# A change to a kernel

A Trainium2 kernel in Tile. Each change is traced through the code before it is run; then its result is given, and at the end why.

## The inputs

From the reference program:

~~~python
D_MODEL = 1024
BATCH = 1
SEQ = 512
DEPTH = 1
DEC_BATCH = 8
DEC_SEQ = 4
PAST_LEN = 256
PAGE_SIZE = 128
D_CONV = 512
CONV_WIDTH = 3
N_HEADS = 8
HEAD_DIM = 64
D_ATTN = N_HEADS * HEAD_DIM
Q_BLOCK = 128
N_GROUPS = 4
EXPERTS_PER_GROUP = 4
N_EXPERTS = N_GROUPS * EXPERTS_PER_GROUP
TOP_K = 2
D_EXPERT = 512
LN_EPS = 1e-5
DEEPNORM_ALPHA = (2 * DEPTH) ** 0.25
DEEPNORM_BETA = (8 * DEPTH) ** -0.25
N_IN = 3 * D_CONV + 3 * D_ATTN + N_HEADS + 2 * D_MODEL
SPLIT_POINTS = (D_CONV, 2 * D_CONV, 3 * D_CONV,
                3 * D_CONV + D_ATTN, 3 * D_CONV + 2 * D_ATTN, 3 * D_CONV + 3 * D_ATTN,
                3 * D_CONV + 3 * D_ATTN + N_HEADS, 3 * D_CONV + 3 * D_ATTN + N_HEADS + D_MODEL)
kernel_name = 'hybrid_conv_fox_hmoe_decode_step'
_drawn_inputs = setup_inputs
def setup_inputs(seed: int = 0) -> dict:
    key = jax.random.key(seed)
    ks = jax.random.split(key, 24)
    n_pages = PAST_LEN // PAGE_SIZE
    n_used = DEC_BATCH * n_pages
    n_pool = n_used + (n_used + 3) // 4
    f32 = jnp.float32
    nrm = lambda k, shape, s: jax.random.normal(k, shape, f32) * s
    page_table = jax.random.permutation(ks[0], n_pool)[:n_used].reshape(DEC_BATCH, n_pages).astype(jnp.int32)
    return {
        'x_prompt': nrm(ks[1], (BATCH, SEQ, D_MODEL), 1.0),
        'x_sample': nrm(ks[2], (DEC_BATCH, DEC_SEQ, D_MODEL), 1.0),
        'cache_k': nrm(ks[3], (DEPTH, n_pool, PAGE_SIZE, N_HEADS, HEAD_DIM), 1.0),
        'cache_v': nrm(ks[4], (DEPTH, n_pool, PAGE_SIZE, N_HEADS, HEAD_DIM), 1.0),
        'cache_logf': jax.nn.log_sigmoid(3.0 + nrm(ks[5], (DEPTH, n_pool, PAGE_SIZE, N_HEADS), 1.0)),
        'state_conv': nrm(ks[6], (DEPTH, DEC_BATCH, CONV_WIDTH - 1, D_CONV), 0.5),
        'page_table': page_table,
        'w_in': nrm(ks[7], (DEPTH, D_MODEL, N_IN), D_MODEL ** -0.5),
        'b_f': 3.0 + nrm(ks[8], (DEPTH, N_HEADS), 0.5),
        'conv_w': nrm(ks[9], (DEPTH, CONV_WIDTH, D_CONV), 0.5),
        'w_conv_out': nrm(ks[10], (DEPTH, D_CONV, D_MODEL), D_CONV ** -0.5),
        'w_attn_out': nrm(ks[11], (DEPTH, D_ATTN, D_MODEL), D_ATTN ** -0.5),
        'w_o': nrm(ks[12], (DEPTH, D_MODEL, D_MODEL), DEEPNORM_BETA * D_MODEL ** -0.5),
        'ln1_g': 1.0 + nrm(ks[13], (DEPTH, D_MODEL), 0.05),
        'ln1_b': nrm(ks[14], (DEPTH, D_MODEL), 0.02),
        'w_group': nrm(ks[15], (DEPTH, D_MODEL, N_GROUPS), D_MODEL ** -0.5),
        'w_router': nrm(ks[16], (DEPTH, D_MODEL, N_EXPERTS), D_MODEL ** -0.5),
        'w1': nrm(ks[17], (DEPTH, N_EXPERTS, D_MODEL, D_EXPERT), D_MODEL ** -0.5),
        'w3': nrm(ks[18], (DEPTH, N_EXPERTS, D_MODEL, D_EXPERT), D_MODEL ** -0.5),
        'w2': nrm(ks[19], (DEPTH, N_EXPERTS, D_EXPERT, D_MODEL), DEEPNORM_BETA * D_EXPERT ** -0.5),
        'ln2_g': 1.0 + nrm(ks[20], (DEPTH, D_MODEL), 0.05),
        'ln2_b': nrm(ks[21], (DEPTH, D_MODEL), 0.02),
    }
def setup_inputs(seed=0):
    import zlib
    import numpy as np
    out = dict(_drawn_inputs(seed))
    spreads = {}
    factors = {'cache_logf': 4.753, 'ln2_b': 2.755}
    for name, (base, spread) in spreads.items():
        noise = np.random.default_rng([zlib.crc32(name.encode()), seed]).standard_normal(out[name].shape)
        drawn = base * np.exp(spread * noise) if base else spread * noise
        out[name] = __import__('jax').numpy.asarray(drawn.astype(out[name].dtype))
    for name, factor in factors.items():
        out[name] = (out[name] * factor).astype(out[name].dtype)
    return out
~~~

## The kernel

This version passes the check below. Parts that the changes do not touch are left out, as marked.

~~~python
from contextlib import ExitStack
import concourse.bass as bass
import concourse.tile as tile
from concourse import mybir
from concourse._compat import with_exitstack
from concourse.masks import make_identity
import concourse._compat as _compat
def _quiet(msg, *args, **kwargs):
    kwargs.pop("level", None)
_compat.warn_once_per_call_stack = _quiet
_compat.log.warn_once_per_call_stack = _quiet
F32 = mybir.dt.float32
# ... lines 13 to 20 left out
D = 1024
NPR = 512
NSM = 32
T = NPR + NSM
HT = T // 2
NT = 5
# ... lines 27 to 39 left out
NRB = 2
NPRE = 6
UN0 = 2
SB = 3
NE0 = 2
TAIL = """add01 mean0- square0- add11 mean1- square1- add20 add21 mean2- square2- inverse0- factor0p norm_pool0-
gain1- inverse1- copy30 copy31 factor1p gain_pool0- gain2- mean3- square3- factor2v offset2- out2s offset_pool0-
copy40 copy41 gain3- mean4- scale1- square4- factor3v offset3- out0s out3s
offset_pool1- out1a gain4- factor4v offset_half40 offset_half41"""
WB = 4
KC = 2
ORDER = (4, 0, 1, 2, 3)
RING = ["pre"] * NPRE + ["rawb"] * NRB + ["raw"] * 2 + ["half"] * 6
LAG = 2
MID = 4
FIRST = (1, 2, 3, 0, 4)
WARM = 8
HOLDO = 0
WS = 1
XF = 3
VCUT = (0, 2, 5, 8)
RV = (0,)
QK0 = 5
QK1 = 4
WX = 1
WU = 1
# ... lines 66 to 73 stand in the diff
ZPE = (3, 4)
AHEAD = 5
THR0 = 16
YB = 2
NXG = 3
VW = 260
LATE = (15, 16, 17)
ACTU = (13, 14)
C_XC, C_BG, C_CG, C_Q, C_K, C_V, C_FG, C_GA, C_GB = 0, 512, 1024, 1536, 2048, 2560, 3072, 3080, 4104
@with_exitstack
def layer_kernel(ctx: ExitStack, tc: tile.TileContext, i_, o_):
    nc = tc.nc
    mm = nc.tensor.matmul
    x_p = i_["x_prompt"].rearrange("a s d -> (a s) d")
    x_s = i_["x_sample"].rearrange("a s d -> (a s) d")
    ck_rows = i_["cache_k"].rearrange("l n p h d -> (l n p) (h d)")
# ... lines 90 to 114 left out
    def rows_of(t):
        return 128 if t < 4 else NSM
    x1d = tc.dram_tile([T, D], F32, name="x1d")
    acc = tc.dram_tile([T, D], F32, name="acc")
    cdr = tc.dram_tile([NH, NPR], F32, name="cdr")
    const = ctx.enter_context(tc.tile_pool(name="const", bufs=1))
    base_p = ctx.enter_context(tc.tile_pool(name="basep", bufs=1))
    psum = ctx.enter_context(tc.tile_pool(name="psum", bufs=1, space=PSUM))
    ph1 = ExitStack()
    p1 = ph1.enter_context(tc.tile_pool(name="p1", bufs=1))
# ... lines 125 to 130 left out
    def ps_mm(name):
        return psum.tile([128, 2, 512], F32, name=name, tag="mm", bufs=2)
    def ps_s(name):
        return psum.tile([128, 512], F32, name=name, tag="s", bufs=2)
    def ps_t(name):
        return psum.tile([128, 4, 128], F32, name=name, tag="t", bufs=1)
    def ps_o(name):
        return psum.tile([128, 4, 128], F32, name=name, tag="o", bufs=1)
    def split(src, shape, name, eng=None, rnd=None):
        h = base_p.tile(shape, F32R, name=name + "h", tag="wh", bufs=WB)
        l = base_p.tile(shape, F32R, name=name + "l", tag="wl", bufs=WB)
        if rnd:
            rnd.tensor_copy(h, src)
        else:
            nc.scalar.activation(h, src, AF.Copy)
        (eng or nc.vector).tensor_sub(l, src, h.bitcast(F32))
        return h, l
    def mm3(out, ah, al, bh, bl, first, last):
        mm(out, al, bh, start=first, stop=False)
        mm(out, ah, bl, start=False, stop=False)
        return mm(out, ah, bh, start=False, stop=last)
    onesb = const.tile([128, 128], BF, name="onesb")
    nc.vector.memset(onesb, 1.0)
    wake = ps_s("wake")
    for a in range(WARM):
        mm(wake, onesb, onesb.unsqueeze(1).to_broadcast([128, 4, 128]), start=True, stop=True)
    ident = const.tile([128, 128], F32, name="ident")
    make_identity(nc, ident)
    def f8(name, dt=F32, shape=None):
        return p1.tile(shape or [128, 4, T], dt, name=name, tag="f8", bufs=5)
    def raw_tile(name, w=256):
        return base_p.tile([128, 8, w], F32, name=name, tag="raw", bufs=2)
    def raw_in(c0, name, w=256):
        r = raw_tile(name, w)
        raw_ins.append(nc.sync.dma_start(r, w_in[:, :, c0:c0 + w]))
        return r
    raw_ins = []
    xa = [f8(f"xa{a}", shape=[128, 2, D]) for a in range(3)]
    def x_in(t):
        n = rows_of(t)
        nc.sync.dma_start(xa[t // 2][:n, t % 2], x_p[t * 128:(t + 1) * 128, :] if t < 4 else x_s)
    x_in(0)
    rv = [raw_tile("wv0", VW)]
    for a in range(2):
        nc.sync.dma_start(rv[0][:, 4 * a:4 * a + 4], w_in[:, 4 * a:4 * a + 4, C_V:C_V + VW])
# ... lines 176 to 179 left out
    rv.append(raw_in(C_V + VW, "wv1", VW))
    bfb = pa.tile([128, NH], F32, name="bfb")
    nc.gpsimd.dma_start(bfb, i_["b_f"].to_broadcast([128, NH]))
    cw = p1.tile([128, 3, 4], F32, name="cw")
    nc.gpsimd.dma_start(cw, i_["conv_w"].rearrange("l j (f p) -> p (l j) f", p=128),
                        allow_slow_non_contiguous=True)
    st_sb = p1.tile([16, 512], F32, name="st_sb", tag="stsb")
    nc.gpsimd.dma_start(st_sb, st_rows)
    ptb = pa.tile([128, 16], I32, name="ptb")
    nc.gpsimd.dma_start(ptb, ptab.rearrange("n j -> (n j)").unsqueeze(0).to_broadcast([128, 16]))
# ... lines 190 to 214 left out
    smp = pa.tile([128, 8, NSM], F32, name="smp")
    sel = const.tile([128, NSM], F32, name="sel")
    halves = [(0, slice(0, HT)), (1, slice(HT, T))]
    def sample_rows(name, smp, w_of, n, part):
        pm = ps_mm(name)
# ... lines 220 to 225 left out
        mm(pm[:NSM, 1, :n], sel, part[:, :n], start=True, stop=True)
        return pm[:NSM, 1, :n]
# ... lines 228 to 232 left out
    for un in range(2):
        hl = []
        cuts = VCUT if un == 0 else (0, 3, 6, 8)
        for a, b in zip(cuts, cuts[1:]):
            with ExitStack() as st:
                if un or a:
                    for i in x0[1::2]:
                        st.enter_context(tc.issue_after(i.ins))
                hl.append(split(rv[un][:, a:b], [128, b - a, VW], "wv",
# ... lines 242 to 245 left out
        for t in (range(NT) if un == 0 else (4, 0, 1, 2, 3)):
            n = rows_of(t)
            if (un, t) == (0, 1):
                with tc.issue_after(xs[1][-1].ins):
                    nc.vector.tensor_reduce(sel, ident.rearrange("p (c j) -> p j c", c=4), axis=AX, op=ALU.add)
            if un == 0 and t + 1 < NT and t:
                xs.append(x_feat(t + 1))
                x0 = xs[min(t + 1, XW)]
            if t < 4:
                pm = ps_mm("pv")
                ts = slice(t * 128, t * 128 + n)
                for k in range(8):
                    if (un, t, k) == (0, 0, XF):
                        xs.append(x_feat(1))
# ... lines 260 to 271 left out
    nc.gpsimd.dma_start(vs_o, v[:NSM, 4])
# ... lines 273 to 282 left out
    if WX:
        with tc.issue_after(ln_done.ins):
# ... lines 285 to 292 left out
    nc.gpsimd.dma_start(fs_o, lft[:NSM, 4])
    held = ExitStack()
    held.enter_context(tc.issue_after(xs[CW][-1].ins))
# ... lines 296 to 300 left out
    nc.gpsimd.affine_select(upto, ones[:, :128], pattern=[[1, 128]], compare_op=ALU.is_ge, fill=0.0,
                            base=0, channel_multiplier=-1)
    upto4 = pa.tile([NSM, NSM], F32, name="upto4")
    nc.gpsimd.affine_select(upto4.rearrange("p (n q) -> p n q", q=4),
                            upto[:NSM, :NSM].rearrange("p (n q) -> p n q", q=4), pattern=[[-4, 8], [0, 4]],
                            compare_op=ALU.is_ge, fill=0.0, base=0, channel_multiplier=1)
    cmask = pa.tile([128, 128], BF, name="cmask")
    nc.gpsimd.memset(cmask, 0.0)
    nc.gpsimd.affine_select(cmask, cmask, pattern=[[-1, 128]], compare_op=ALU.is_ge, fill=-BIG,
                            base=0, channel_multiplier=1)
    later = pa.tile([128, 128], F32, name="later")
    nc.gpsimd.affine_select(later, ones[:, :128], pattern=[[-1, 128]], compare_op=ALU.is_gt, fill=0.0,
                            base=0, channel_multiplier=1)
    before = const.tile([128, 128], BF, name="before")
    nc.gpsimd.affine_select(before, ones[:, :128], pattern=[[1, 128]], compare_op=ALU.is_gt, fill=0.0,
                            base=0, channel_multiplier=-1)
    rsel = pa.tile([NH, 4, NH, 4], F32, name="rsel")
    nc.gpsimd.affine_select(rsel, ones[:NH, :128].rearrange("p (a b c) -> p a b c", a=4, b=NH),
                            pattern=[[0, 4], [1, NH], [0, 4]], compare_op=ALU.is_equal, fill=0.0,
                            base=0, channel_multiplier=-1)
    prow = const.tile([128, 1], I32, name="prow")
    nc.gpsimd.iota(prow, pattern=[[0, 1]], base=0, channel_multiplier=1)
    pcol = const.tile([128, 1], F32, name="pcol")
    nc.vector.tensor_copy(pcol, prow)
    slot = const.tile([128, CAP], BF, name="slot")
    nc.gpsimd.iota(slot, pattern=[[1, CAP]], base=1, channel_multiplier=0,
# ... lines 327 to 332 left out
    coln = p1.tile([128, 2, 8, 4], F32, name="coln", tag="trc", bufs=2)
    nc.gpsimd.iota(coln[:, 0], pattern=[[1, 8], [0, 4]], base=0, channel_multiplier=0,
                   allow_small_or_imprecise_dtypes=True)
    nc.gpsimd.iota(coln[:, 1], pattern=[[0, 8], [1, 4]], base=0, channel_multiplier=0,
                   allow_small_or_imprecise_dtypes=True)
    smask = pa.tile([128, 2, 32], BF, name="smask")
    for g in range(2):
        a = p1.tile([128, 32], F32, name="sma", tag="tra", bufs=2)
        b = p1.tile([128, 32], F32, name="smb", tag="trb", bufs=2)
# ... lines 342 to 351 left out
    def page(rows, x, slot_):
        nc.gpsimd.indirect_dma_start(out=pages[slot_ // 4][:, slot_ % 4], out_offset=None, in_=rows,
# ... lines 354 to 356 left out
    def proj_steps(wh, wl, box, name="pj"):
        pm = ps_mm(name)
# ... lines 359 to 365 left out
        box.append(pm[:, :, :HT])
# ... lines 367 to 384 left out
    stT = p1.tile([128, 4, 16], F32, name="stT")
    ych, ycl = f8("ych", F32R), f8("ycl", F32R)
    ctl = p1.tile([128, 4, 2 + 16], F32, name="ctl")
    def conv_steps():
        for un in range(2):
# ... lines 390 to 393 left out
            for c in range(2):
# ... lines 395 to 397 left out
                cg = p1.tile([128, T], F32, name="cg", tag="tra", bufs=2)
# ... lines 399 to 403 left out
                U = p1.tile([128, 2 + NPR + 48], F32, name="U", tag="trb", bufs=2)
                Us = U[:, 2 + NPR:].rearrange("p (n r) -> p n r", r=6)
# ... lines 406 to 408 left out
                nc.vector.tensor_mul(U[:, 2 + HT:2 + NPR], cg[:, HT:NPR], pm[:, 1, :NPR - HT])
                nc.vector.tensor_mul(Us[:, :, 2:6], cg[:, NPR:].rearrange("p (n q) -> p n q", q=4),
                                     pm[:, 1, NPR - HT:].rearrange("p (n q) -> p n q", q=4))
                V = p1.tile([128, T], F32, name="V", tag="trc", bufs=2)
                Vs = V[:, NPR:].rearrange("p (n q) -> p n q", q=4)
                nc.vector.tensor_scalar(V[:, :NPR], U[:, 0:NPR], cw[:, 0, f:f + 1], None, op0=ALU.mult)
                nc.vector.tensor_scalar(Vs, Us[:, :, 0:4], cw[:, 0, f:f + 1], None, op0=ALU.mult)
                for j in (1, 2):
                    nc.vector.scalar_tensor_tensor(V[:, :NPR], U[:, j:j + NPR], cw[:, j, f:f + 1], V[:, :NPR],
# ... lines 418 to 420 left out
                nc.vector.tensor_copy(ctl[:, f, 0:2], U[:, NPR:NPR + 2])
                nc.vector.tensor_copy(ctl[:, f, 2:].rearrange("p (n r) -> p n r", r=2), Us[:, :, 4:6])
                vs.append(V)
# ... lines 424 to 444 left out
    for t in range(3):
        mm(cpv[:, (t + 1) * NH:32], ones[:, :128], lft[:, t].unsqueeze(1).to_broadcast([128, 3 - t, NH]),
# ... lines 447 to 449 left out
    esb = pa.tile([NH, NSM], F32, name="esb")
    cpo = ps_o("cpo").rearrange("p a b -> p (a b)")
    mm(cpo[:NH, :NSM], lft[:NSM, 4], upto4, start=True, stop=True)
    nc.vector.tensor_copy(esb, cpo[:NH, :NSM])
    es = esb.rearrange("p (n q) -> p n q", q=4)
    nege = pa.tile([NH, NSM], F32, name="nege")
# ... lines 456 to 464 left out
    cc = p1.tile([NH, NPR], F32, name="cc", tag="stsb")
# ... lines 466 to 475 left out
    def scores(pr, i):
        if i == 0:
            ckbs[pr] = pa.tile([128, 2, NPR], F32, name="ckb", tag="ckb", bufs=2)
            for hh in range(2):
                nc.gpsimd.dma_start(ckbs[pr][:, hh], cdr[2 * pr + hh:2 * pr + hh + 1, :].to_broadcast([128, NPR]))
        if i == 1:
            h_ = base_p.tile([128, 2, NPR], F32R, name="qkh", tag="wh", bufs=WB)
            l_ = base_p.tile([128, 2, NPR], F32R, name="qkl", tag="wl", bufs=WB)
            for a, src in enumerate((qT, kT)):
                nc.scalar.activation(h_[:, a], src[:, pr, :NPR], AF.Copy)
                nc.vector.tensor_sub(l_[:, a], src[:, pr, :NPR], h_[:, a].bitcast(F32))
# ... lines 487 to 490 left out
        for hh in range(2):
            rs = slice(64 * hh, 64 * hh + 64)
            S = ps_s("S")
# ... lines 494 to 510 left out
            out.append(pp)
# ... lines 512 to 515 left out
    def weights_t(i, pp):
        ptp = ps_mm("ptp")
        for hh in range(2):
            for j in range(i + 1):
                nc.tensor.transpose(ptp[:, hh, j * 128:(j + 1) * 128], pp[hh][:, j * 128:(j + 1) * 128], ident)
        pt = pa.tile([128, 2, 512], F32, name="at_pt", tag="at_pt", bufs=2)
        n = 128 * (i + 1)
        nc.scalar.activation(pt[:, :, :n], ptp[:, :, :n], AF.Copy)
        return pt
    def values(pr, i, pt):
        po = (ps_t if i % 2 else ps_o)("po")[:, 0]
        for j in range(i + 1):
            for hh in range(2):
                h = 2 * pr + hh
                mm(po[64 * hh:64 * hh + 64], v[:, j, h * HD:(h + 1) * HD], pt[:, hh, j * 128:(j + 1) * 128],
                   start=j == 0, stop=j == i, skip_group_check=True)
        nc.scalar.activation(OT[:, pr, i * 128:(i + 1) * 128], po, AF.Copy)
    jobs = [(pr, i) for pr in range(4) for i in range(4)]
    pp = scores(*jobs[0])
    for x, (pr, i) in enumerate(jobs):
        if x == 13:
            lg = pa.tile([16, PG, NH], F32, name="lg", tag="ckb", bufs=2)
            nc.gpsimd.indirect_dma_start(out=lg.rearrange("p a b -> p (a b)"), out_offset=None, in_=cf_rows,
                                         in_offset=bass.IndirectOffsetOnAxis(ap=pt16[:, 0:1], axis=0))
        run(rest, 1)
        nxt = scores(*jobs[x + 1]) if x + 1 < len(jobs) else None
        pt = weights_t(i, pp)
        run(rest, 1)
        values(pr, i, pt)
        pp = nxt
    lps = ps_t("lps")
    lpv = lps.rearrange("p a b -> p (a b)")[:, :128].rearrange("p (h x) -> p h x", h=NH)
    for h in range(NH):
        nc.tensor.transpose(lpv[:, h], lg[:, :, h], ident[:16, :16])
    lt = pa.tile([128, 16, NH], F32, name="lt", tag="lt")
    nc.vector.tensor_copy(lt.rearrange("p x h -> p h x"), lpv)
    run(rest, 1)
    dps = ps_o("dps")
    lt0, lt1 = (lt[:, 8 * j:8 * j + 8].rearrange("p x h -> p (x h)") for j in range(2))
    mm(dps[:, 0, 64:], later, lt1, start=True, stop=True)
    mm(dps[:, 0, :64], later, lt0, start=True, stop=False)
    mm(dps[:, 0, :64], ones[:, :128], lt1, start=False, stop=True)
    dd = pa.tile([128, 2, 64], F32, name="dd", tag="dd")
    nc.vector.tensor_copy(dd, dps[:, 0].rearrange("p (a b) -> p a b", a=2))
    for g in range(2):
        tg = NPR + 16 * g
# ... lines 562 to 570 left out
        for n in range(4):
            nc.vector.tensor_mul(eqr[:, n], rsel[:, n],
                                 es[:, 4 * g + n:4 * g + n + 1, :].to_broadcast([NH, NH, 4]))
        eqf = eqr.rearrange("p a b c -> p (a b c)")
        dde = pa.tile([128, 2, 32, 4], F32, name="dde", tag="dde")
        for j in range(2):
            nc.vector.tensor_copy(dde[:, j], dd[:, j, 32 * g:32 * g + 32].unsqueeze(2).to_broadcast([128, 32, 4]))
        run(rest, 2)
        S = ps_s("Ss")
        mm(S[:, 256:288], eqf, ones[:NH, :32], start=True, stop=False)
        mm(S[:, 256:288], rsel.rearrange("p a b c -> p (a b c)"), nege, start=False, stop=False)
        for pr in range(4):
            mm(S[:, 256:288], qbd[:, pr].rearrange("p a b -> p (a b)"), kT[:, pr, NPR:], start=False, stop=False)
# ... lines 584 to 611 left out
        nc.tensor.transpose(ptp[:NSM, 2], pp[:, 256:288], ident)
        pt = pa.tile([128, 3, 128], F32, name="spt", tag="at_pt", bufs=2)
        nc.vector.tensor_copy(pt[:, :2], ptp[:, :2])
        nc.vector.tensor_copy(pt[:NSM, 2], ptp[:NSM, 2])
# ... lines 616 to 624 left out
        mm(po, pt[:NSM, 2], v[:NSM, 4], start=False, stop=True, skip_group_check=True)
# ... lines 626 to 653 left out
    cpo = p1.tile([2, 512], F32, name="cpo", tag="tra", bufs=2)
# ... lines 655 to 659 left out
    cso = p1.tile([16, 512], F32, name="cso", tag="tra", bufs=2)
# ... lines 661 to 675 left out
    def raw_load(src, name):
# ... lines 677 to 686 left out
        if ring["n"] in LATE:
            with tc.issue_after(first.ins):
                ld = nc.gpsimd.dma_start(r, src)
        elif ring["n"] in ACTU:
            with tc.issue_after(last_x1.ins):
                ld = nc.sync.dma_start(r, src)
        else:
            with ExitStack() as st:
                if ring["n"] > NPRE:
                    st.enter_context(tc.issue_after(x_load.ins))
                ld = nc.sync.dma_start(r, src)
        loads.append(ld)
        if ring["n"] > THR0:
            tc.add_manual_dep(ld.ins, loads[-1 - AHEAD].ins.name,
# ... lines 701 to 705 left out
    def branch(w_out, c_gate, sh, sl, first):
        late = []
        def output(f, e, wh, wl, c):
            m = mix[f // 4][:, f % 4]
            py = ps_mm("py")
# ... lines 711 to 719 left out
        for un in range(4):
# ... lines 721 to 723 left out
            if len(ring["e"]) < NPRE and (un >= UN0 or not first):
                with tc.issue_after(raw_ins[-1].ins):
                    ring["e"].append(raw_load(units[len(ring["e"])], "we"))
            for c in range(2):
# ... lines 728 to 730 left out
                e = p1.tile([128, T], F32, name="sg", tag=("tra", "trb", "trc")[f % 3], bufs=2)
# ... lines 732 to 735 left out
                late.append((f, e, wh, wl, c))
# ... lines 737 to 742 left out
    for f in range(4):
        with ExitStack() as st:
            if HOLDO:
                st.enter_context(tc.issue_after(ko_last.ins))
                st.enter_context(tc.issue_after(cso_last.ins))
# ... lines 748 to 758 left out
    p2 = ctx.enter_context(tc.tile_pool(name="p2", bufs=1))
    msm = p2.tile([128, 8, NSM], F32, name="msm", tag="soh", bufs=2)
    for a in range(2):
        nc.vector.tensor_copy(msm[:, 4 * a:4 * a + 4], mix[a][:, :, NPR:])
    rbig = halves_of("rbig", [128, 2, D])
    xgs = []
    for b in range(NXG):
        xgs.append(p2.tile([128, D], F32, name=f"xg{b}"))
# ... lines 767 to 771 left out
    x_load = nc.sync.dma_start(rsm[:NSM], x_s)
    def lnw(i, w):
        for a, nm_ in enumerate((f"ln{i}_g", f"ln{i}_b")):
            nc.sync.dma_start(w[a], i_[nm_].to_broadcast([128, D]))
# ... lines 776 to 778 left out
    for a in range(2):
        nc.gpsimd.tensor_mul(wr3[:, a, :, :NR], wrr,
                             gb[:, a].unsqueeze(2).to_broadcast([128, 8, NR]))
# ... lines 782 to 784 left out
    def bc(ap, k):
        return ap.unsqueeze(len(ap.shape)).to_broadcast(list(ap.shape) + [k])
# ... lines 787 to 789 left out
    nc.vector.tensor_copy(tokc[:, :, 0], pcol.to_broadcast([128, NT]))
# ... lines 791 to 795 left out
    nc.gpsimd.affine_select(thr, thr, pattern=[[-1, 4], [1, 4]], compare_op=ALU.is_ge, fill=-2.0e-38,
                            base=0, channel_multiplier=0)
# ... lines 798 to 804 left out
        nc.vector.bn_aggr(m[:, 0:2], stt[:n, t])
        i = nc.vector.tensor_scalar(m[:, 2:3], m[:, 1:2], EPS, None, op0=ALU.add)
        nc.scalar.activation(m[:, 2:3], m[:, 2:3], AF.Sqrt)
        nc.vector.reciprocal(m[:, 3:4], m[:, 2:3])
        return m, i
    warm = p2.tile([128, 1], F32, name="warm")
    nc.vector.memset(warm, 1.0)
    def warm_sqrt():
        nc.scalar.activation(warm, warm, AF.Sqrt)
    warm_sqrt()
    lgt = small("lgt", [NT, NR])
    rank = small("rank", [NT, NR])
    goh = small("goh", [NT, NG])
    asb = small("asb", [NT, NG, EG], BF)
    lpart = p2.tile([128, NT, 128], F32, name="lpart", tag="xgl", bufs=1)
    for a in (lgt, rank, goh, asb):
        nc.gpsimd.memset(a, 0.0)
    pps = ps_s("pps")
    sums_last = []
    def parts_of(x, n, cm=None):
        t = order[x]
        m = rows_of(t)
        pp = (ps_t if x % 2 == 0 else ps_o)("zT")
        for k in range(4):
            nc.tensor.transpose(pp[:, k, :m], res[t][:m, (4 * n + k) * 128:(4 * n + k + 1) * 128], ident[:m, :m])
        zT = p2.tile([128, 4, 128], F32, name="zT", tag=("hh", "hl")[x % 2], bufs=1)
        nc.scalar.activation(zT[:, :, :m], pp[:, :, :m], AF.Copy)
        pl = ps_s("pl")
        for k in range(4):
            mm(pl[32 * k:32 * k + 32, :m], wr3[:, 0, 4 * n + k], zT[:, k, :m], start=True, stop=True,
               skip_group_check=True)
        if n == 0:
            nc.vector.tensor_copy(lpart[:, x, :m], pl[:, :m])
            return
        sums_last.append(nc.vector.tensor_add(lpart[:, x, :m], lpart[:, x, :m], pl[:, :m]))
        mm(pl[:m, 256:256 + NR], lpart[:, x, :m], sel[:, :NR], start=True, stop=True)
        sc = mvs[:m, t]
        lg_ = lgt[:m, x]
        nc.vector.scalar_tensor_tensor(lg_, pl[:m, 256:256 + NR], sc[:, 3:4], cm[:m], op0=ALU.mult, op1=ALU.add)
        dv = p2.tile([128, 5, 4, 4], F32, name="dv", tag="dv", bufs=2)
        l5 = lg_.rearrange("p (r j) -> p r j", j=4)
        nc.vector.tensor_sub(dv[:m], l5.unsqueeze(2).to_broadcast([m, 5, 4, 4]),
                             l5.unsqueeze(3).to_broadcast([m, 5, 4, 4]))
        nc.vector.tensor_tensor(dv[:m], dv[:m], thr[:m].unsqueeze(1).to_broadcast([m, 5, 4, 4]), op=ALU.is_gt)
        nc.vector.tensor_reduce(rank[:m, x].rearrange("p (r i) -> p r i", i=4), dv[:m], axis=AX, op=ALU.add)
        nc.vector.tensor_single_scalar(goh[:m, x], rank[:m, x, :NG], 0.0, op=ALU.is_equal)
        nc.vector.scalar_tensor_tensor(asb[:m, x], rank[:m, x, NG:].rearrange("p (g e) -> p g e", g=NG), 1.0,
                                       goh[:m, x].unsqueeze(2).to_broadcast([m, NG, EG]),
                                       op0=ALU.is_le, op1=ALU.mult)
        if x < NT - 1:
            mm(pps[:, (x + 1) * NE:NT * NE],
               onesb, asb[:, x].rearrange("p g e -> p (g e)").unsqueeze(1).to_broadcast([128, NT - 1 - x, NE]),
               start=x == 0, stop=False, skip_group_check=True)
    copies = []
    def ln1_out(x):
        t = order[x]
        m = rows_of(t)
        sc = mvs[:m, t]
        x1 = p2.tile([128, D], F32, name="x1", tag="y", bufs=YB)
        if x < NT - 1:
            nc.scalar.activation(x1[:m], res[t][:m], AF.Identity, bias=sc[:, 4:5], scale=sc[:, 3:4])
            nc.vector.tensor_mul(x1[:m], x1[:m], ln_g[:m])
            nc.gpsimd.tensor_add(x1[:m], x1[:m], ln_b[:m])
        else:
            for a in range(2):
                cs = slice(512 * a, 512 * a + 512)
                with tc.issue_after((cm_last if a else agg_last).ins):
                    nc.vector.scalar_tensor_tensor(x1[:m, cs], res[t][:m, cs], sc[:, 0:1], ln_g[:m, cs],
                                                   op0=ALU.subtract, op1=ALU.mult)
                if a == 0:
                    nc.scalar.activation(x1[:m, cs], x1[:m, cs], AF.Copy, scale=sc[:, 3:4])
                    nc.gpsimd.tensor_add(x1[:m, cs], x1[:m, cs], ln_b[:m, cs])
                else:
                    with tc.issue_after(sums_last[-1].ins):
                        nc.vector.scalar_tensor_tensor(x1[:m, cs], x1[:m, cs], sc[:, 3:4], ln_b[:m, cs],
                                                       op0=ALU.mult, op1=ALU.add)
        q = {"s": nc.sync, "a": nc.scalar, "g": nc.gpsimd}
        rows = slice(t * 128, t * 128 + m)
        w = q[X1Q[x]].dma_start(x1d[rows, :], x1[:m])
        if x >= AQ0:
            copies.append(lambda: q[ACQ[x]].dma_start(acc[rows, :], x1[:m]))
        else:
            q[ACQ[x]].dma_start(acc[rows, :], x1[:m])
        return w
    todo = []
    for n in range(2):
        cs = slice(n * 512, (n + 1) * 512)
        hl = []
        for a in range(2):
            raw = raw_o[2 * n + a]
            for b in range(2):
                hl.append(split(raw[:, 2 * b:2 * b + 2], [128, 2, 512], "wo"))
        for x in (FIRST if n == 0 else range(NT)):
            t = order[x]
            if (n, x) == (0, 3):
                ones2 = p2.tile([128, 128], F32, name="ones2", tag="soh", bufs=2)
                nc.gpsimd.memset(ones2, 1.0)
                wsum = p2.tile([128, 2, 32], F32, name="wsum", tag="dv", bufs=2)
                nc.vector.tensor_reduce(wsum, wr3.rearrange("p a k j -> p a j k"), axis=AX, op=ALU.add)
                pcb = ps_s("pcb")
                mm(pcb[:, :64], ones2, wsum.rearrange("p a j -> p (a j)"), start=True, stop=True)
                nc.vector.tensor_copy(cb.rearrange("p a j -> p (a j)"), pcb[:, :64])
            m = rows_of(t)
            if t < 4:
                pm = ps_mm("po")
# ... lines 910 to 922 left out
                sc, agg_last = ln_scale(m, t)
                cm = p2.tile([128, NR], F32, name="cm", tag="cm", bufs=2)
                nc.vector.scalar_tensor_tensor(sc[:, 4:5], sc[:, 0:1], -1.0, sc[:, 3:4], op0=ALU.mult, op1=ALU.mult)
                cm_last = nc.vector.scalar_tensor_tensor(cm[:m], cb[:m, 0, :NR], sc[:, 4:5], cb[:m, 1, :NR], op0=ALU.mult,
                                               op1=ALU.add)
            if todo:
                todo.pop()()
            todo.append(lambda x=x, n=n: parts_of(x, n))
            if n == 1:
                def both(x=x, cm=cm):
                    parts_of(x, 1, cm)
                    if x < NT - 1:
                        ln1_out(x)
                todo[-1] = both
    todo.pop()()
    last_x1 = ln1_out(NT - 1)
    flat = "p t e -> p (t e)"
    asf = asb.rearrange("p t g e -> p t (g e)")
    mm(pps[:, :NT * NE], before, asf.rearrange(flat), start=False, stop=True, skip_group_check=True)
    pos = small("pos", [NT, NE], BF)
    nc.vector.scalar_tensor_tensor(pos.rearrange(flat), pps[:, :NT * NE], 1.0, asf.rearrange(flat),
                                   op0=ALU.add, op1=ALU.mult)
    gat = small("gat", [NE])
    gix = small("gix", [NE], I32)
    onehot = {}
    def onehots(e):
        oh = p2.tile([128, NT, CAP], BF, name="soh", tag="soh", bufs=2)
        nc.vector.tensor_tensor(oh, slot.unsqueeze(1).to_broadcast([128, NT, CAP]), bc(pos[:, :, e], CAP),
                                op=ALU.is_equal)
        onehot[e] = oh
        return oh
    def to_index(e, me):
        return nc.vector.tensor_scalar(gix[:CAP, e:e + 1], me, FAR, None, op0=ALU.add)
    def place(e):
        pmt = ps_s("pmt")
        oh = onehots(e)
        for x in range(NT):
            mm(pmt[:CAP, :5], oh[:, x], mv[:, x, e], start=x == 0, stop=x == NT - 1)
# ... lines 961 to 963 left out
        nc.vector.tensor_reduce(gat[:CAP, e:e + 1], pmt[:CAP, 2:5], axis=AX, op=ALU.add)
    def gather(e):
        return nc.gpsimd.indirect_dma_start(out=xgs[e % NXG][:CAP], out_offset=None, in_=x1d,
                                     in_offset=bass.IndirectOffsetOnAxis(ap=gix[:CAP, e:e + 1], axis=0),
                                     bounds_check=T - 1, oob_is_err=False)
    def place_early(e):
        oh = onehots(e)
        pm0 = ps_s("pm0")
        for x in range(NT):
            mm(pm0[:CAP, :1], oh[:, x], tokh[:, x:x + 1], start=x == 0, stop=x == NT - 1)
        return to_index(e, pm0[:CAP, :1]), gather(e)
    def gates_early(e):
        oh = onehot[e]
        pg0 = ps_s("pg0")
        for x in range(NT):
            mm(pg0[:CAP, :3], oh[:, x], mv[:, x, e, 2:5], start=x == 0, stop=x == NT - 1)
        nc.vector.tensor_reduce(gat[:CAP, e:e + 1], pg0[:CAP, :3], axis=AX, op=ALU.add)
    gix0, first = place_early(0)
    second = place_early(1)[1]
    with tc.issue_after(second.ins), tc.issue_after(last_x1.ins):
        for a in copies:
            a()
    gl = lgt[:, :, :NG]
    el = lgt[:, :, NG:]
    oh1 = small("oh1", [NT, NE])
    oh2 = small("oh2", [NT, NE])
    nc.vector.scalar_tensor_tensor(oh1, rank[:, :, NG:], 0.0, asf, op0=ALU.is_equal, op1=ALU.mult)
    nc.vector.tensor_sub(oh2, asf, oh1)
    pick = p2.tile([128, NT, NE], F32, name="pick", tag="dv", bufs=2)
    m1, m2, gm = small("m1", [NT]), small("m2", [NT]), small("gm", [NT])
    nc.vector.tensor_mul(pick, oh1, el)
    nc.vector.tensor_reduce(m1, pick, axis=AX, op=ALU.add)
    nc.vector.tensor_mul(pick, oh2, el)
    nc.vector.tensor_reduce(m2, pick, axis=AX, op=ALU.add)
    ge = small("ge", [NT, 4])
    nc.vector.tensor_mul(ge, goh, gl)
    nc.vector.tensor_reduce(gm, ge, axis=AX, op=ALU.add)
    nc.vector.tensor_sub(ge, gl, bc(gm, 4))
    nc.scalar.activation(ge, ge, AF.Exp)
    pg = small("pg", [NT])
    nc.vector.tensor_reduce(pg, ge, axis=AX, op=ALU.add)
# ... lines 1005 to 1016 left out
    nc.vector.tensor_mul(wb, wa, w2e)
    gt = small("gt", [NT, NE])
    gr = p2.tile([128, NT, NE], F32, name="gr", tag="dv", bufs=2)
    nc.vector.tensor_mul(gt, oh1, bc(wa, NE))
    nc.vector.tensor_mul(gr, oh2, bc(wb, NE))
    nc.vector.tensor_add(gt, gt, gr)
    mv = small("mv5", [NT, NE, 5], BF)
    nc.vector.tensor_copy(mv[:, :, :, 0:2], tokc.unsqueeze(2).to_broadcast([128, NT, NE, 2]))
    nc.vector.tensor_copy(mv[:, :, :, 2], gt)
    nc.vector.tensor_sub(gr, gt, mv[:, :, :, 2])
    nc.vector.tensor_copy(mv[:, :, :, 3], gr)
    nc.vector.tensor_sub(gr, gr, mv[:, :, :, 3])
    nc.vector.tensor_copy(mv[:, :, :, 4], gr)
    over = small("over", [NT, NE])
    nc.vector.tensor_scalar(over, pos, float(CAP + 1), None, op0=ALU.is_ge)
    nc.vector.tensor_mul(over, over, gt)
    pmax = small("pmax", [1])
    nc.vector.tensor_reduce(pmax, pos.rearrange(flat), axis=AX, op=ALU.max)
    pmT = ps_s("pmT")
    nc.tensor.transpose(pmT[:1, :128], pmax, ident)
    flag = small("flag", [1])
    nc.vector.tensor_reduce(flag[:1], pmT[:1, :128], axis=AX, op=ALU.max)
    flagi = small("flagi", [1], I32)
    nc.vector.tensor_copy(flagi[:1], flag[:1])
    def pieces(raw, name):
        out = []
        for b in range(2):
            ring["p"] += 1
            pool = ring["p"] <= PE0 or (ring["p"] > P0 and ring["p"] % PM == 0)
            with ExitStack() as st:
                if not pool and ring["p"] <= 8:
                    st.enter_context(tc.issue_after(gix0.ins))
                out.append(split(raw[:, 2 * b:2 * b + 2], [128, 2, 512], name, nc.gpsimd if pool else None))
        return out
    def x_t(e):
        xh = p2.tile([128, 8, CAP], F32R, name="xgh", tag="xgh", bufs=1)
        xl = p2.tile([128, 8, CAP], F32R, name="xgl", tag="xgl", bufs=1)
        for q in range(2):
            pp = (ps_t if q == 0 else ps_o)("xgT")
            for k in range(4):
# ... lines 1057 to 1075 left out
    def h_t(su, tag=None):
# ... lines 1077 to 1085 left out
        h_done.append((nc.scalar.activation(hh, pp[:, :, :CAP], AF.Copy),
# ... lines 1087 to 1092 left out
    def down_mm(py, hl, hh, hl_, ks=range(4)):
        for k in ks:
            wh, wl = hl[k // 2]
            pe_last.append(mm3(py[:CAP], hh[:, k], hl_[:, k], wh[:, k % 2], wl[:, k % 2], k == 0, k == 3))
    def down_half(e, n, hh, hl_):
        hl = down_pieces(e, n)
        py = ps_s("py")
        down_mm(py, hl, hh, hl_)
        return py[:CAP]
    def down(e, hh, hl_):
# ... lines 1103 to 1106 left out
        nc.gpsimd.indirect_dma_start(out=acc, out_offset=bass.IndirectOffsetOnAxis(ap=gix[:CAP, e:e + 1], axis=0),
# ... lines 1108 to 1111 left out
    def onehots_t(e):
        if not ohT:
            ohT["all"] = pr_p.tile([CAP, KC, NT, 128], F32R, name="ohT", tag="pre", bufs=NPRE)
        ohp = psum.tile([CAP, NT, 128], BF, name="ohp", tag="o", bufs=1)
        for x in range(NT):
            nc.tensor.transpose(ohp[:, x], onehot[e][:, x], identb)
        ohT[e] = ohT["all"][:, e - E0]
        nc.vector.tensor_copy(ohT[e], ohp)
    def keep_half(e, n, py):
        cs = slice(n * 512, (n + 1) * 512)
        yh, yl = yhl[e][:, 0, cs], yhl[e][:, 1, cs]
        return (nc.scalar.activation(yh, py, AF.Copy, scale=gat[:CAP, e:e + 1]),
                nc.vector.scalar_tensor_tensor(yl, py, gat[:CAP, e:e + 1], yh.bitcast(F32), op0=ALU.mult,
                                               op1=ALU.subtract))
    def down_kept(e, hh, hl_):
        yhl[e] = p2.tile([CAP, 2, D], F32R, name="yhl", tag="rawb", bufs=NRB)
        for n in range(2):
            keep_half(e, n, down_half(e, n, hh, hl_))
    nxt = x_t(0)
    su = None
    for e in range(NE):
        pab = ps_mm("pab")
        cur = nxt
        if e == NE - 1:
            ht = h_t(su)
        up(e, 0, pab, *cur)
        if e == 0:
            for a in range(2):
                gates_early(a)
            for a in range(2, NXG + 1):
                place(a)
                gather(a)
        if su is not None and e < NE - 1:
            ht = h_t(su)
        if e == NE - 1:
            (down if e - 1 < E0 else down_kept)(e - 1, *ht)
            for a in range(E0, NE - 1):
                onehots_t(a)
# ... lines 1150 to 1154 left out
            gather(e + 1 + NXG)
        if e == NE - 1:
            su = glu(pab)
            ht2 = h_t(su, "xgl")
            with tc.issue_after(h_done[-1][1].ins):
                onehots_t(e)
        if su is not None and e < NE - 1:
            (down if e - 1 < E0 else down_kept)(e - 1, *ht)
        if e < NE - 1:
            su = glu(pab)
        if e == NE // 2:
            top = nc.values_load(flagi[:1, 0:1], min_val=0, max_val=T)
    zt = []
    def z_load(x):
        t = order[x]
        if x % 2 == 0:
            zt.append(pr_p.tile([128, 2, D], F32, name="z", tag="pre", bufs=NPRE))
        m = rows_of(t)
        z = zt[-1][:m, x % 2]
        nc.sync.dma_start(z, acc[t * 128:t * 128 + m, :])
    def z_part(x, e, ns=(0, 1)):
        m = rows_of(order[x])
        for n in ns:
            cs = slice(n * 512, (n + 1) * 512)
            mm(pz[x][n][:m], ohT[e][:, x, :m], yhl[e][:, 1, cs], start=e == E0, stop=False)
            pe_last.append(mm(pz[x][n][:m], ohT[e][:, x, :m], yhl[e][:, 0, cs], start=False,
                              stop=e == NE - 1 and x not in ZPE))
    pz = {}
    def z_bank(x):
        if x == 2:
            pz[x] = [(ps_t, ps_o)[n]("pz2").rearrange("p a b -> p (a b)") for n in range(2)]
        elif x == SB:
            pz[x] = [ps_s("pz3") for n in range(2)]
        else:
            p = ps_mm("pz")
            pz[x] = [p[:, n] for n in range(2)]
        for e in range(E0, NE - 1):
            z_part(x, e)
    for x in range(3):
# ... lines 1194 to 1256 left out
    rows = [Rows(t, zt[x // 2][:, x % 2], tc.keep_in_program_order) for x, t in enumerate(order)]
    e = NE - 1
    yhl[e] = p2.tile([CAP, 2, D], F32R, name="yhl", tag="rawb", bufs=NRB)
    py = ps_s("py")
    down_mm(py, down_pieces(e, 0), *ht2)
    keep_half(e, 0, py[:CAP])
    py = ps_s("py")
    with ExitStack() as st:
        for i in h_done[-1]:
            st.enter_context(tc.issue_after(i.ins))
# ... lines 1267 to 1271 left out
    for x in range(NE0):
        rows[x].add(0, pz[x])
    for i in keep_half(e, 1, py[:CAP]):
        tc.keep_in_program_order(i)
    with tc.issue_after(pe_last[-1].ins):
        for x in range(NE0, 3):
            z_part(x, e, (0,))
    with tc.issue_after(pe_last[-1].ins):
        for x in range(3):
            z_part(x, e, (1,))
    for x in (3, 4):
        with tc.issue_after(pe_last[-1].ins):
            z_bank(x)
            z_part(x, e)
        if x in ZPE:
            for n in range(2):
                mm(pz[x][n][:rows[x].m], ident[:rows[x].m, :rows[x].m], rows[x].half(n), start=False, stop=True)
    for a in TAIL.split():
        f, x, n = a[:-1].rstrip("0123456789"), int(a[len(a[:-1].rstrip("0123456789")):][0]), a[-1]
        r = rows[x]
        if f in ("add", "copy"):
            getattr(r, f)(int(n), pz[x])
        elif f == "offset_half":
            r.offset_half(int(n))
        elif f in ("factor", "out"):
            getattr(r, f)({"p": nc.gpsimd, "v": nc.vector, "s": nc.sync, "a": nc.scalar}[n])
        else:
            getattr(r, f)()
    with tc.If(top > CAP):
        for e in range(E0, NE):
            yo = p2.tile([CAP, D], F32, name="yo", tag="xgl", bufs=1)
            nc.vector.tensor_add(yo, yhl[e][:, 0].bitcast(F32), yhl[e][:, 1].bitcast(F32))
            nc.gpsimd.indirect_dma_start(out=acc, out_offset=bass.IndirectOffsetOnAxis(ap=gix[:CAP, e:e + 1], axis=0),
                                         in_=yo, in_offset=None, bounds_check=T - 1, oob_is_err=False,
                                         compute_op=ALU.add)
        govd = tc.dram_tile([NE, 128, NT], F32, name="govd")
        nc.sync.dma_start(govd.rearrange("e p t -> p t e"), over, allow_slow_non_contiguous=True)
        bo = halves_of("bo", [128, 2, D])
        base = [bo[t // 2][:, t % 2] for t in range(4)] + [xgs[0]]
        for t in range(NT):
            m = rows_of(t)
            nc.sync.dma_start(base[t][:m], acc[t * 128:t * 128 + m, :])
        with tc.For_i(0, NE, 1) as e:
            gov = p2.tile([128, NT], F32, name="gov")
            nc.sync.dma_start(gov.unsqueeze(1), govd[bass.ds(e, 1)].rearrange("e p t -> p e t"))
            wup = []
            for w in (w1, w3):
                wt = halves_of("wt", [128, 1, 4, 512])
                for a in range(2):
                    nc.sync.dma_start(wt[a], w[:, bass.ds(e, 1), 4 * a:4 * a + 4])
                wup.append(wt)
            wdn = []
            for n in range(2):
                wt = base_p.tile([128, 1, 4, 512], F32, name="wt2", tag="raw", bufs=2)
                nc.sync.dma_start(wt, w2[:, bass.ds(e, 1), :, n * 512:(n + 1) * 512])
                wdn.append(wt)
            for t in range(NT):
                m = rows_of(t)
                xt = p2.tile([128, D], F32, name="xt", tag="xgl", bufs=1)
                nc.sync.dma_start(xt[:m], x1d[t * 128:t * 128 + m, :])
                xT = p2.tile([128, 8, 128], F32, name="xoT", tag="xgh", bufs=1)
# ... lines 1333 to 1338 left out
                pab = ps_mm("pabo")
# ... lines 1340 to 1350 left out
                for n in range(2):
                    cs = slice(n * 512, (n + 1) * 512)
                    py = ps_s("pyo")
                    for k in range(4):
                        mm(py[:m], hT[:, k, :m], wdn[n][:, 0, k], start=k == 0, stop=k == 3)
                    nc.vector.scalar_tensor_tensor(base[t][:m, cs], py[:m], gov[:m, order.index(t):order.index(t) + 1], base[t][:m, cs],
                                                   op0=ALU.mult, op1=ALU.add)
        for t in range(NT):
            r = Rows(t, base[t])
# ... lines 1360 to 1374 left out
def kernel(**inputs):
# ... lines 1376 to 1381 left out
    arrays, ins, outs = {}, {}, []
    for name in _INS:
        a = _np.ascontiguousarray(inputs[name])
        arrays[f"in_{name}_dram"] = a
        ins[name] = nc.dram_tensor(f"in_{name}_dram", a.shape, _mybir.dt.from_np(a.dtype), kind="ExternalInput").ap()
    for i, (shape, dtype) in enumerate(_OUTS):
        dt = _mybir.dt.from_np(_np.dtype(dtype))
        outs.append(nc.dram_tensor(f"out_{i}_dram", shape, dt, kind="ExternalOutput").ap())
    with _tile.TileContext(nc) as tc:
        layer_kernel(tc, ins, outs)
    r = _run(nc, [arrays], core_ids=[0])
    return tuple(r.results[0][f"out_{i}_dram"] for i in range(len(_OUTS)))
~~~

## The check

Each version is built for the chip and then run in the instruction-level simulator with its race detector on. The run must end, and the outputs must be finite and agree with the reference within bounds. A version can fail by a data race, a semaphore race, a deadlock, NaN or inf, wrong values, a read of memory that it has not written, or a refusal by the build. The simulator fills memory that was never written with NaN and refuses most reads of bytes that still belong to an earlier tile. Tile gives a tile its slot at its first write; tiles of one tag take their slots in the order in which the code first writes them, while other ready work may be reordered; a deadlock over slots is found when the kernel is built.

## Change 1, to the kernel above

~~~diff
--- before.py
+++ after.py
@@ -66,8 +66,8 @@
 XW = 3
 CW = 3
 X1Q = "gggaa"
-ACQ = "gggaa"
-AQ0 = 3
+ACQ = "ggggg"
+AQ0 = 2
 PE0 = 2
 P0 = 1000
 PM = 2
~~~

### Trace

1. The diff has one hunk with two constants.
 - `ACQ = "gggaa"` becomes `"ggggg"`: the copies of `x1` into `acc` for x = 3 and x = 4 move from `nc.scalar` to `nc.gpsimd`.
 - `AQ0 = 3` becomes `2`: the copy for x = 2 is now appended to `copies` and traced later. The buffers touched are the `x1` tiles (tag `"y"`, `bufs=YB`), `x1d` and `acc`. No PSUM bank or shape changes.

2. Legality of the queue move. `q[ACQ[x]].dma_start(acc[rows, :], x1[:m])` is a plain F32 SBUF to DRAM copy with no cast. The Trainium skill's DMA page has GpSimd issue plain copies through SWDGE, so the operand and engine are legal. `ACQ` still has five letters for x = 0..4. This closes.

3. Closure capture. Does the lambda read the right `x1` when it runs late? `copies.append(lambda: q[ACQ[x]].dma_start(acc[rows, :], x1[:m]))` sits inside `ln1_out(x)`, so `x`, `rows`, `x1`, `m` and `q` are locals of one call. Each call makes its own cell, so three deferred copies name three different tiles. This closes on `def ln1_out(x):`.

4. Slots of tag `"y"`. The line is `x1 = p2.tile([128, D], F32, name="x1", tag="y", bufs=YB)` with `YB = 2`. First writes come in order of x:
 - x = 0 in slot 0, readers: the `x1d` write and an immediate `acc` copy.
 - x = 1 in slot 1, same readers.
 - x = 2 takes slot 0 after x = 0 is released; readers: the `x1d` write at once and the `acc` copy deferred.
 - x = 3 takes slot 1 after x = 1 is released; its `acc` copy is deferred.
 - x = 4 needs the slot of x = 2 (or of x = 3), and both tiles still have a deferred reader.
 Before the change only x = 3 and x = 4 were deferred. They fill exactly two slots, and x = 4 could take slot 0 because x = 2 had been copied at once. Now three tiles await deferred copies in two slots.

5. Can the deferred copy of x = 2 run ahead of the x = 4 write? A tile's release depends on all its accessors, so the slot opens only once that copy has finished. Ready work may be reordered, so trace order alone does not settle it; the edges do. The copies are traced in
`with tc.issue_after(second.ins), tc.issue_after(last_x1.ins):`.
 An edge is added for instructions on the same engine as the named one. `second = place_early(1)[1]` is the return of `gather(1)`, an `nc.gpsimd.indirect_dma_start`. The copies are now all on gpsimd, so every one is issued behind `gather(1)`. `last_x1` is the `x1d` write of x = 4 on `X1Q[4] = "a"`, the scalar queue, so that second block adds no edge to gpsimd copies.

6. What does `gather(1)` wait on? It has `in_=x1d` with an index-dependent offset, so it reads any row of `x1d`. It must follow every earlier-traced write of `x1d`, among them `w = q[X1Q[x]].dma_start(x1d[rows, :], x1[:m])` for x = 4. That write reads the x = 4 tile, whose first write is the vector `scalar_tensor_tensor(x1[:m, cs], res[t][:m, cs], ...)` at `last_x1 = ln1_out(NT - 1)`. That first write needs a free `"y"` slot.

7. The chain closed up: the x = 4 first write waits for the release of x = 2; the release waits for the `acc` copy of x = 2; the copy is issued after `gather(1)`; `gather(1)` waits for the x = 4 write into `x1d`; that waits for the x = 4 first write. This is a cycle. Taking slot 1 does not help, because x = 3's copy is behind `gather(1)` too.

8. Could an earlier cut free a slot? `ln1_out(NT - 1)` runs before `place_early(0)` and before the loop `for a in copies: a()`. No printed line runs a copy sooner, and `YB` is used at 2. The cycle needs no timing assumption.

9. Remaining place: ordering on `acc`. The deferred copies write `acc` rows, and later indirect accumulates write `acc` as well. They are traced after the copies, so tracked dependencies cover them; moving the queue from scalar to gpsimd does not remove that tracking. No fault earlier than the cycle arises there.

10. Weighing: the legality, closure and `acc` order checks close. The slot cycle of tag `"y"` is certain on every schedule and is met while slots are allocated, before any value is computed. The forecast is a deadlock over slots, found at build.

Verdict before the run: it deadlocks (chance of passing: 3 in 100).

### Result

The version deadlocked.

~~~text
DeadlockException: Deadlock detected!
Tile x1_4869 (needed by I-4870, InstTensorScalarPtr from kernel.py::872) is waiting for a slot of tag 'y' of pool 'p2' (bufs=2); all of that tag's slots are held by x1_4782, x1_4822.
Tile weh_5063 (needed by I-5065, InstActivation from kernel.py::145) is waiting for a slot of tag 'wh' of pool 'basep' (bufs=4); all of that tag's slots are held by weh_4979, weh_4983, weh_4999, weh_5003.
Tile soh_5800 (needed by I-5801, InstTensorTensor from kernel.py::950) is waiting for a slot of tag 'soh' (without tag= or offset=, a tile's tag is its name) of pool 'p2' (bufs=2); all of that tag's slots are held by soh_5432, soh_5616.
If the tiles on a line above must be live at the same time, raise bufs= for their tag or give some of them another tag.
  line 1390, in kernel: with _tile.TileContext(nc) as tc:
~~~

## Trying a fix

Step 7 found it: `x1_4869` is the x = 4 tile, and `x1_4782` and `x1_4822` are those of x = 2 and 3, holding both tag `y` slots. Deferred copies must stop reading these tiles. Reading `x1d` instead keeps both new constants and needs no third slot.

~~~diff
--- before.py
+++ after.py
@@ -883,5 +883,5 @@
         w = q[X1Q[x]].dma_start(x1d[rows, :], x1[:m])
         if x >= AQ0:
-            copies.append(lambda: q[ACQ[x]].dma_start(acc[rows, :], x1[:m]))
+            copies.append(lambda: q[ACQ[x]].dma_start(acc[rows, :], x1d[rows, :]))
         else:
             q[ACQ[x]].dma_start(acc[rows, :], x1[:m])
~~~

Each `x1` tile with a deferred copy is now released by its `x1d` write, which waits for no gather, so x = 4 gets a slot. The copy reads the same F32 rows after that tracked write, and later accumulates still follow it on `acc`. The new risk is a DRAM to DRAM transfer on the gpsimd queue, and a second fault behind the `weh` and `soh` lines; those waits look downstream of the cycle. Chance of passing: 88 in 100.

The patched version passed the check.

The run confirms that the slot cycle is gone and the outputs agree; the patched version was not run on a chip. The patch cures the fault and keeps both constants. It gives up the copy from SBUF: each deferred copy now reads `x1d` and depends on that tile's `x1d` write, which `gather(1)` already waits for. `YB = 3`, if space allows, or `AQ0 = 3`, which drops the deferral of x = 2, were other places; neither was run.

## Why change 1 failed

A slot is released only when every accessor of its tile is done, and the next tile of the tag takes it at its first write; both follow from Tile's rules. So where the held tiles fill all the slots of a tag, their readers must not all be queued behind work that needs the next tile of that tag. Before the change x = 2 was copied at once, so its slot reached x = 4; `AQ0 = 2` took that away.

On a chip. The build stops while the instructions are being ordered, so no program exists and nothing reaches a chip.

The trace in hindsight. The cause was reached as the message gives it. Steps 4 to 7 decided it and hold. The passing run bears them out: the patched version leaves the order of the copies behind `gather(1)` as it was and changes only what they read.

Step 7's remark that slot 1 does not help is settled by the message, which lists both holders. By the code, `AQ0 = 2` with the old `ACQ` (not run) also closes a cycle: x = 2 is on gpsimd behind `gather(1)`, and x = 3 is on scalar behind `last_x1`. The new `ACQ` with `AQ0 = 3` (not run) leaves the slot of x = 2 free.

To carry over. When a tile's reader is deferred behind another instruction, count the tiles of that tag held until then against `bufs`, and check whether the instruction waited for itself depends on a later tile of the same tag.
